# A change to a kernel

A Trainium2 kernel in Tile. Each change is traced through the code before it is run; then its result is given, and at the end why.

## The inputs

From the reference program:

~~~python
D_MODEL = 1024
BATCH = 1
SEQ = 2048
DEPTH = 1
HEAD_DIM = 64
N_ATTN_HEADS = 12
ATTN_WIDTH = N_ATTN_HEADS * HEAD_DIM
N_FOURIER_GROUPS = 4
FOURIER_GROUP_DIM = 64
FOURIER_WIDTH = N_FOURIER_GROUPS * FOURIER_GROUP_DIM
MIX_WIDTH = ATTN_WIDTH + FOURIER_WIDTH
IN_PROJ_WIDTH = 3 * ATTN_WIDTH + FOURIER_WIDTH
DILATED_PATTERNS = ((128, 1), (512, 4), (2048, 16))
N_REL_BUCKETS = 32
REL_MAX_DISTANCE = 1024
D_FF = 2816
CONV_WIDTH = 3
EPS = 1e-6
NEG_INF = -1e30
kernel_name = "hymba_dilated_fnet_convglu_block"
_first_inputs = setup_inputs
_narrow_inputs = setup_inputs
~~~

The reference program's inputs, by name, type and shape:

~~~text
x: float32 [1, 2048, 1024]
norm_mix_gain: float32 [1, 1024]
w_in: float32 [1, 1024, 2560]
attn_out_gain: float32 [1, 768]
rel_bias_table: float32 [32, 12]
fourier_w: float32 [1, 4, 64, 64]
fourier_b: float32 [1, 4, 64]
fourier_out_gain: float32 [1, 256]
w_out: float32 [1, 1024, 1024]
norm_ffn_gain: float32 [1, 1024]
w_gate: float32 [1, 1024, 2816]
w_val: float32 [1, 1024, 2816]
conv_w: float32 [1, 3, 2816]
conv_b: float32 [1, 2816]
w_down: float32 [1, 2816, 1024]
final_norm_gain: float32 [1024]
~~~

## The kernel

This version passes the check below. Parts that the changes do not touch are left out, as marked.

~~~python
import math
from contextlib import ExitStack
import numpy as np
import concourse.bass as bass
import concourse.tile as tile
import concourse.bass_isa as bass_isa
from concourse import mybir
F32 = mybir.dt.float32
F16 = mybir.dt.float16
BF16 = mybir.dt.bfloat16
I32 = mybir.dt.int32
AF = mybir.ActivationFunctionType
OP = mybir.AluOpType
AX = mybir.AxisListType.X
PSUM = bass.MemoryType.PSUM
DRAM = bass.MemoryType.DRAM
S = 2048
D = 1024
# ... lines 19 to 21 left out
KT = D // 128
AW = NH * HD
FW = 256
DFF = 2816
NF = DFF // 128
NK = NF // 2
EPS = 1e-6
# ... lines 29 to 33 left out
R_MIX, R_ATT, R_FOU, R_FFN, R_CW, R_CB = 0, 8, 14, 16, 24, 24 + 3 * NF
N_ROWS = R_CB + NF
def _shape_constants():
# ... lines 37 to 41 left out
    for b, (_, d) in enumerate(BRANCHES):
# ... lines 43 to 59 left out
    hi = tw.astype(np.float16)
    lo = (tw - hi.astype(np.float64)).astype(np.float16)
    dft = np.stack([hi, lo], 0).transpose(3, 2, 1, 0, 4).copy()
# ... lines 63 to 65 left out
    for k, m in enumerate((np.cos(a), np.sin(a))):
# ... lines 67 to 75 left out
def sub(ap, off, dims):
    return bass.AP(tensor=ap.tensor, offset=ap.offset + off, ap=dims)
class Block:
    def __init__(self, tc, io, dbg=None, pairs=NP, stop=None):
        self.tc, self.nc, self.io = tc, tc.nc, io
# ... lines 81 to 84 left out
    def all_max(self, amax, name, n=1):
        t = self.small.tile([128, n], F32, name=name + "_a")
        self.nc.gpsimd.partition_all_reduce(t, amax, 128, bass_isa.ReduceOp.absmax)
        return t
    def pow2(self, amax, up, name, n=1, reduced=False):
        nc, sm = self.nc, self.small
# ... lines 91 to 96 left out
        inv = sm.tile([128, n], F32, name=name + "_i")
        nc.vector.tensor_scalar(inv, p, 2.0 ** -up, None, op0=OP.mult)
        return s, inv
    def split(self, hi, lo, src, scale):
        nc = self.nc
        nc.scalar.activation(hi, src, AF.Copy, scale=scale)
        nc.vector.scalar_tensor_tensor(lo, src, scale, hi, op0=OP.mult, op1=OP.subtract)
    def split_w(self, hi, lo, src, scale):
        nc = self.nc
        nc.vector.tensor_scalar(src, src, scale, None, op0=OP.mult)
        nc.scalar.activation(hi, src, AF.Copy)
        nc.gpsimd.tensor_tensor(lo, src, hi, op=OP.subtract)
# ... lines 109 to 116 stand in the diff
            nc.vector.tensor_scalar(v, v, EPS, None, op0=OP.add)
        y = sm.tile([128, n], F32, name=name + "_y")
        nc.scalar.activation(y, v, AF.Sqrt)
        r = sm.tile([128, n], F32, name=name + "_r")
        nc.vector.reciprocal(r, y)
        t = sm.tile([128, n], F32, name=name + "_t")
        nc.vector.tensor_tensor(t, r, v, op=OP.mult)
        nc.vector.tensor_tensor(t, t, r, op=OP.mult)
        nc.vector.tensor_scalar(t, t, -0.5, 1.5, op0=OP.mult, op1=OP.add)
        nc.vector.tensor_tensor(r, r, t, op=OP.mult)
        return r
    def rsqrt(self, r, v, name):
        nc, sm = self.nc, self.small
        t = sm.tile([128, v.shape[-1]], F32, name=name + "_q")
        tt, ts = nc.vector.tensor_tensor, nc.vector.tensor_scalar
# ... lines 132 to 138 left out
    def mm3(self, out, lh, ll, rh, rl, first, last):
# ... lines 140 to 142 left out
        t.matmul(out, ll, rh, start=False, stop=last)
    def dma(self, dst, src):
        return self.nc.sync.dma_start(dst, src)
    def in_order(self, i0, i1=None):
        last = {}
        for i in self.nc.cur_bb.bb.instructions[i0:i1]:
            if i.engine in last:
                self.tc.add_manual_dep(i, last[i.engine].name, mybir.DependencyInfo(
                    mybir.DependencyClass.NoSync, mybir.DependencyReason.DATA), reason="order")
            last[i.engine] = i
    def run(self):
        tc, nc, io = self.tc, self.nc, self.io
        with ExitStack() as ctx:
            ec = ctx.enter_context
            self.const = ec(tc.tile_pool(name="const", bufs=1))
            self.dram = ec(tc.tile_pool(name="dram", bufs=1, space=DRAM))
            with self.pool("smK", 1) as self.small:
# ... lines 160 to 162 left out
            self.x2_d = self.dram.tile([S, D], F32, name="x2_d")
            self.wst = ec(self.pool("wst", 2))
            with ExitStack() as mid:
                ec = mid.enter_context
                with self.pool("smA", 3) as self.small:
# ... lines 168 to 172 left out
                self.gc = ctx.enter_context(self.pool("ga", 1))
                self.A0 = self.gc.tile([128, 7, 2, 4, 128], F16, name="A0")
                self.small = ec(self.pool("smB", 3))
                self.h2T = ec(self.pool("h2", 1)).tile([128, 2, KT, S], F16, name="h2T")
                self.out_proj()
                if self.stop == "x2":
# ... lines 179 to 181 left out
            with self.pool("smD", 3) as self.small:
                self.down()
    def pool(self, name, bufs, space=None, **kw):
        if space is None:
            return self.tc.tile_pool(name=name, bufs=bufs, reuse_waits="tile", **kw)
        return self.tc.tile_pool(name=name, bufs=bufs, space=space, reuse_waits="tile", **kw)
    def consts(self):
        nc, io, c = self.nc, self.io, self.const
# ... lines 190 to 194 left out
        for r0, n, key, off in ((R_MIX, 8, "norm_mix_gain", 0), (R_ATT, 6, "attn_out_gain", 0),
                                (R_FOU, 2, "fourier_out_gain", 0), (R_FFN, 8, "norm_ffn_gain", 0),
                                (R_CW, 3 * NF, "conv_w", 0), (R_CB, NF, "conv_b", 0)):
            nc.scalar.dma_start(rows[r0:r0 + n], sub(io[key], off, [[128, n], [1, 128]]))
        self.vec = c.tile([128, 128], F32, name="vec")
        with self.tc.tile_pool(name="psc", bufs=1, space=PSUM) as ps:
            t = ps.tile([128, 512], F32, name="t")
            nc.tensor.transpose(t[:, :128], rows, self.eye)
            nc.vector.tensor_copy(self.vec, t[:, :128])
        rp.release()
        vec = self.vec
        gm = c.tile([128, 4], F32, name="gm")
        for j, (a, b) in enumerate(((R_MIX, R_ATT), (R_ATT, R_FOU), (R_FOU, R_FFN), (R_FFN, R_CW))):
            nc.vector.tensor_reduce(gm[:, j:j + 1], vec[:, a:b], axis=AX, op=OP.max, apply_absolute_value=True)
# ... lines 209 to 211 left out
        sm = c.tile([128, 4], F32, name="sm")
# ... lines 213 to 218 left out
        for j, (a, b) in ((0, (R_MIX, R_ATT)), (1, (R_ATT, R_FFN)), (3, (R_FFN, R_CW))):
            nc.vector.tensor_scalar(self.gs[:, a:b], vec[:, a:b], sm[:, j:j + 1], None, op0=OP.mult)
    def load_w(self, src, col, width, row_w, kts, tag, up=13, split_pool=None, name=None):
        nc = self.nc
        st = self.wst.tile([128, kts, width], F32, name="wst_" + tag)
        nc.sync.dma_start(st, sub(src, col, [[row_w, 128], [128 * row_w, kts], [1, width]]))
        am = self.small.tile([128, 1], F32, name="am_" + tag)
        nc.vector.tensor_reduce(am, st.rearrange("p k n -> p (k n)"), axis=AX, op=OP.max, apply_absolute_value=True)
        s, inv = self.pow2(am, up, "w" + tag)
# ... lines 228 to 230 left out
    def to_T(self, rows_of, dst, kt0, kts, gcol, mk, n_t0, n_t):
        nc = self.nc
        for k in range(kts):
# ... lines 234 to 236 left out
            sl = slice(n_t0 * 128, (n_t0 + n_t) * 128)
            self.split(dst[:, 0, kt0 + k, sl], dst[:, 1, kt0 + k, sl], t[:, :n_t * 128],
                       self.gs[:, gcol + k:gcol + k + 1])
    def mixer(self):
        tc, nc, io = self.tc, self.nc, self.io
# ... lines 242 to 244 left out
        with ExitStack() as ctx:
# ... lines 246 to 249 left out
            with self.pool("fu", 1) as fu, self.pool("pv", 1) as pv, self.pool("psS", 1, PSUM) as self.ps:
# ... lines 251 to 272 left out
                with self.pool("fg", 1, side="right") as fg:
                    v1 = self.v_units(pv, 1)
# ... lines 275 to 291 left out
    def bias_vectors(self, bv):
        nc, io, c = self.nc, self.io, self.const
        if True:
# ... lines 295 to 301 left out
            for j in range(3):
                t = self.mmtile()
                sl = slice(j * 384, (j + 1) * 384)
# ... lines 305 to 314 left out
    def x_chunk(self, xr, c):
        nc, io = self.nc, self.io
        rows = []
        for j in range(4):
# ... lines 319 to 321 left out
            sq = xr.tile([128, D], BF16, name="sq", bufs=1)
            ss = self.small.tile([128, 1], F32, name="xss")
# ... lines 324 to 332 left out
    def values(self, pv, wv, j, t2s):
        nc, io, hT = self.nc, self.io, self.hT
        w, inv = wv
# ... lines 336 to 339 left out
        for t2 in t2s:
            o = self.mmtile()
            for a in range(2):
                tok = slice((2 * t2 + a) * 128, (2 * t2 + a + 1) * 128)
# ... lines 344 to 360 left out
    def qk_max(self, i):
        if i == 0:
            self.qk_m = self.small.tile([128, 2], F32, name="am_qk")
        self.nc.vector.tensor_reduce(self.qk_m[:, i:i + 1], self.qk_w[:, i].rearrange("p k n -> p (k n)"), axis=AX, op=OP.max,
                                     apply_absolute_value=True)
        if i:
            self.qk_m = self.all_max(self.qk_m, "wqk", 2)
    def qk_scale(self, p):
        nc, st = self.nc, self.qk_w
        s, inv = self.pow2(self.qk_m, 13, "wqk", 2, reduced=True)
# ... lines 371 to 393 left out
    def qk_units(self, p):
# ... lines 395 to 400 left out
        def part(c, i, k):
            sl = slice(c * 512, (c + 1) * 512)
# ... lines 403 to 408 left out
            hi = qp.tile([128, 512], F16, name="qkh", bufs=2)
            lo = qp.tile([128, 512], F16, name="qkl", bufs=2) if i == 0 else Kl[:, sl]
# ... lines 411 to 435 left out
        self.bias[p, b] = t
# ... lines 437 to 450 left out
    def plan(self, p):
        at = lambda n, fn: self.timers.setdefault(40 * p + n, []).append(fn)
        n = p + 1
        last = n == self.pairs
# ... lines 455 to 492 left out
    def attention(self, hT):
        nc, tc = self.nc, self.tc
        i0 = len(nc.cur_bb.bb.instructions)
        self.timers, self.pipe, self.R0, self.Ro, self.bias, self.vb = {}, [], {}, {}, {}, {}
# ... lines 497 to 504 left out
        for p in range(self.pairs):
# ... lines 506 to 508 left out
            for b in self.order(p):
                for R, groups, fin in self.batches(p, b):
                    for tiles, h, t0, done in groups:
# ... lines 512 to 519 left out
                        if p + 2 == self.pairs and count == 36:
                            assert next(fill, None) is None
                            hT.release()
                            self.wp = tc.alloc_tile_pool(name="wp", bufs=1, side="right", reuse_waits="tile")
# ... lines 524 to 604 left out
    def mixed(self, p, q4, Rs, e, eng, put):
        m = self.merge(p, Rs, e, eng)
        store = lambda: self.rows_dma(m.rearrange("p (t h) r -> p t h r", h=2), self.attn_d, p * 128, AW, 1, 0,
# ... lines 608 to 623 left out
        for pp, tt, dims, tok in parts:
# ... lines 625 to 631 left out
    def group(self, p, h, b, tiles, R, t0):
# ... lines 633 to 636 left out
        hs = slice(h * 64, h * 64 + 64)
# ... lines 638 to 655 left out
        (Tq, Kd, Kl), alpha, bias, vb = self.qk[p], self.al[p], self.bias[p, b], self.vb[p, b]
# ... lines 657 to 710 left out
        nc, sm = self.nc, self.small
# ... lines 712 to 721 left out
        nc, at, sm = self.nc, self.at, self.small
# ... lines 723 to 739 left out
    def fourier_in(self, wf, uT, c):
        sl = slice(c * 512, (c + 1) * 512)
# ... lines 742 to 748 left out
    def channel_map(self, xr):
        nc, io, sm = self.nc, self.io, self.small
# ... lines 751 to 766 left out
        cw = self.fu.tile([128, 2, 2, 2, 128], F16, name="cw")
        self.split(cw[:, 0], cw[:, 1], cwf, s[:, 0:1])
        self.cw, self.cinv = cw, self.const.tile([128, 1], F32, name="cinv")
        nc.vector.tensor_copy(self.cinv, cinv)
    def fourier(self, fp, uT, inv, fill):
        nc, io, sm = self.nc, self.io, self.small
        cw, cinv = self.cw, self.cinv
        self.kap = self.const.tile([128, 4], F32, name="kap")
        kp = self.kap[:, 0:1]
        nc.vector.tensor_tensor(kp, inv, cinv, op=OP.mult)
# ... lines 777 to 782 left out
        X = [G[:, r] for r in range(9)]
        Y = [None] + [G[:, 8 + r] for r in range(1, 8)]
        def residue(r, n):
# ... lines 786 to 789 left out
            tok = slice(r, S - 15 + r, 16)
# ... lines 791 to 799 left out
        A, B = OP.add, OP.subtract
        tt = nc.vector.tensor_tensor
# ... lines 802 to 816 left out
    def dft16(self, fp, X, Y):
        nc, io = self.nc, self.io
        tt = nc.vector.tensor_tensor
        stt = nc.vector.scalar_tensor_tensor
        ts = nc.vector.tensor_scalar
        A, B, M = OP.add, OP.subtract, OP.mult
# ... lines 823 to 831 left out
        tt(X[0], X[0], X[8], op=A)
# ... lines 833 to 843 left out
        def ends(s1, C, Sn):
            put(s1, C, Sn, B)
            put(16 - s1, C, Sn, A)
        tt(a, E[0], E[4], op=A)
        tt(b, E[0], E[4], op=B)
        tt(e, E[1], E[3], op=A)
        tt(f, E[1], E[3], op=B)
        tt(E[0], a, E[2], op=A)
        put(0, E[0], e, A)
        put(8, E[0], e, B)
        tt(a, a, E[2], op=B)
        tt(E[1], Mm[1], Mm[3], op=B)
        ends(4, a, E[1])
        stt(E[1], f, c, b, op0=M, op1=A)
        stt(E[3], f, -c, b, op0=M, op1=A)
        tt(e, Mm[1], Mm[3], op=A)
        stt(a, e, c, Mm[2], op0=M, op1=A)
        stt(b, e, c, Mm[2], op0=M, op1=B)
# ... lines 862 to 864 left out
        stt(g, O[2], c, O[0], op0=M, op1=A)
        stt(h, O[2], -c, O[0], op0=M, op1=A)
        ts(a, O[1], k1, None, op0=M)
        stt(a, O[3], k3, a, op0=M, op1=A)
# ... lines 869 to 871 left out
        tt(C1, g, a, op=A)
        tt(C7, g, a, op=B)
        tt(C3, h, b, op=A)
        tt(C5, h, b, op=B)
        g, h = X[8], X[7]
        stt(g, Pp[2], c, Y4, op0=M, op1=A)
        stt(h, Pp[2], c, Y4, op0=M, op1=B)
        ts(a, Pp[1], k3, None, op0=M)
        stt(a, Pp[3], k1, a, op0=M, op1=A)
        ts(b, Pp[1], k1, None, op0=M)
        stt(b, Pp[3], -k3, b, op0=M, op1=A)
        tt(e, a, g, op=A)
        ends(1, C1, e)
        tt(f, a, g, op=B)
        ends(7, C7, f)
        tt(Y[1], b, h, op=A)
        ends(3, C3, Y[1])
        tt(Y[2], b, h, op=B)
        ends(5, C5, Y[2])
    def out_weights(self, fp):
        nc, io, sm = self.nc, self.io, self.small
# ... lines 893 to 895 left out
        for n in range(2):
            st, am = [], sm.tile([128, 2], F32, name="am_o")
            for i in range(2):
                t = self.wst.tile([128, KT, 256], F32, name="wst_v")
                nc.sync.dma_start(t, sub(io["w_out"], n * 512 + i * 256, [[D, 128], [128 * D, KT], [1, 256]]))
                nc.vector.tensor_reduce(am[:, i:i + 1], t.rearrange("p k n -> p (k n)"), axis=AX, op=OP.max,
                                        apply_absolute_value=True)
                st.append(t)
            nc.vector.tensor_tensor(am[:, 0:1], am[:, 0:1], am[:, 1:2], op=OP.max)
            s, inv = self.pow2(am[:, 0:1], 13, "wo")
# ... lines 906 to 911 left out
    def fourier_out(self):
        nc, io, sm = self.nc, self.io, self.small
# ... lines 914 to 917 left out
        rows, stat = {}, {}
# ... lines 919 to 924 left out
        def squares(g, q):
            if q == 0:
                stat[g] = sm.tile([128, 8], F32, name="fss")
            for i in (2 * q, 2 * q + 1):
                sq = self.wp.tile([128, AW], F32, name="fo", bufs=2)
                nc.scalar.activation(sq[:, :FW], rows[8 * g + i], AF.Square, accum_out=stat[g][:, i:i + 1])
        def norm(g):
            ss = stat[g]
# ... lines 933 to 938 left out
        def scale(g, h):
            for i in range(4 * h, 4 * h + 4):
                t = rows[8 * g + i]
                nc.vector.tensor_scalar(t, t, stat[g][:, i:i + 1], None, op0=OP.mult)
        def turn(c, k):
# ... lines 944 to 948 left out
            sl = slice(c * 512, (c + 1) * 512)
# ... lines 950 to 1002 left out
    def square_rows(self, c):
        self.ss = self.small.tile([128, 4], F32, name="mss")
        for j in range(4):
            sq = self.wp.tile([128, AW], F32, name="fo", bufs=2)
            self.nc.scalar.activation(sq, self.rows[c][j], AF.Square, accum_out=self.ss[:, j:j + 1])
    def scale_rows(self, c):
        nc, sm, ss = self.nc, self.small, self.ss
# ... lines 1010 to 1019 left out
    def out_proj(self):
        tc, nc, io, sm = self.tc, self.nc, self.io, self.small
        with ExitStack() as ctx:
# ... lines 1023 to 1025 left out
            w, mTs, hs = self.wo, self.mTs, {}
            mk = lambda: ps.tile([128, 512], F32, name="tr", bufs=4)
            def project(c, j):
                mT = mTs[c]
                x = op.tile([128, D], F32, name="x2", bufs=2)
                p = op.tile([128, D], F32, name="p2", bufs=2)
                self.tok_dma(x, 4 * c + j, io["x"], D)
                self.tok_dma(p, 4 * c + j, self.p_d, D)
                js = slice(j * 128, (j + 1) * 128)
                for n in range(2):
                    ns = slice(n * 512, (n + 1) * 512)
# ... lines 1037 to 1041 left out
                self.tok_dma(x, 4 * c + j, self.x2_d, D, out=True)
                sq = op.tile([128, D], BF16, name="sq", bufs=1)
                ss = sm.tile([128, 1], F32, name="xss")
                nc.scalar.activation(sq, x, AF.Square, accum_out=ss)
                r = self.rstd(ss, D, "xr")
                h = op.tile([128, D], F32, name="h2", bufs=6)
                nc.vector.tensor_scalar(h, x, r, None, op0=OP.mult)
                hs.setdefault(c, []).append(h)
            def turned(c):
                for k in range(KT):
                    t = mk()
                    for j in range(4):
                        nc.tensor.transpose(t[:, j * 128:(j + 1) * 128], hs[c][j][:, k * 128:(k + 1) * 128], self.eye)
                    cuts = [(slice(0, 512), 512 * c - 64)]
                    if c == 0:
                        cuts = [(slice(0, 64), 0), (slice(64, 128), S - 64), (slice(128, 512), 64)]
                    for sl, t0 in cuts:
                        d = slice(t0, t0 + sl.stop - sl.start)
                        self.split(self.h2T[:, 0, k, d], self.h2T[:, 1, k, d], t[:, sl], self.gs[:, R_FFN + k:R_FFN + k + 1])
# ... lines 1061 to 1078 left out
    def glu(self):
        tc, nc, io = self.tc, self.nc, self.io
        H = S // 2
        self.a_d = self.dram.tile([NF, 128, S], F32, name="a_d")
        self.a_max = self.gc.tile([128, 3, NF], F32, name="a_max")
        nc.vector.memset(self.a_max[:, 2], 0.0)
        self.wmax = self.gc.tile([128, NF], F32, name="wmax")
        self.winv = self.gc.tile([128, NK], F32, name="winv")
        self.wscl = self.gc.tile([128, NK], F32, name="wscl")
        h = self.h2T
        with ExitStack() as ctx:
            ec = ctx.enter_context
            T = ec(self.pool("T", 1, side="right")).tile([128, 3, 2, 4, H], F16, name="T")
            gp = self.gp = ec(self.pool("gp", 1))
            ps = self.psC = ec(self.pool("psC", 1, PSUM))
            B = {"11": h[:, :, 0:4, :H], "12": h[:, :, 0:4, H:], "21": h[:, :, 4:8, :H], "22": h[:, :, 4:8, H:]}
            B.update(T1=T[:, 0], T2=T[:, 1], T3=T[:, 2], T4=B["12"])
            self.A1 = gp.tile([128, 7, 2, 4, 128], F16, name="A1")
            W = [self.W0, self.glu_weights(1, False)]
            def prod(n, a, b, first=True, last=True, again=False, halves=False):
                for cs in ((0,), (1,)) if halves else ((0, 1),):
                    for k in range(4):
                        for (x, y) in ((0, 0), (0, 1), (1, 0)):
                            for c in cs:
                                sl = slice(c * 512, (c + 1) * 512)
                                nc.tensor.matmul(bank[n][:, sl], A[:, a, x, k], B[b][:, y, k, sl],
                                                 start=first and k == 0 and (x, y) == (0, 0),
                                                 stop=last and k == 3 and x == 1, skip_group_check=again)
            A, inv = W[0]
            bank = {n: ps.tile([128, H], F32, name=n) for n in "XYZW"}
            for n, a, b in (("X", 0, 1), ("Z", 3, 2)):
                prod(n, a, "11", last=False)
                prod(n, b, "21", first=False)
            for n, a, b in (("Y", 0, 1), ("W", 3, 2)):
                prod(n, a, "12", last=False)
                prod(n, b, "22", first=False)
            go = ec(self.pool("go", 1))
            gt, val = [go.tile([128, S], F32, name=n) for n in ("gt", "val")]
            with self.pool("tt", 1) as tt:
                self.h_sums(tt, B)
            ga = ec(self.pool("gact", 1))
            for j in range(NF):
                if j:
                    gt, val = [go.tile([128, S], F32, name=n) for n in ("gt", "val")]
                else:
                    for n, d in (("X", gt[:, :H]), ("Y", gt[:, H:]), ("Z", val[:, :H]), ("W", val[:, H:])):
                        nc.scalar.activation(d, bank[n], AF.Copy)
                if j:
                    A, inv = W[j % 2]
                    bank = {n: ps.tile([128, H], F32, name=n) for n in "XYZW"}
                    p1 = ga.tile([128, H], F32, name="p1")
                    add, sub_ = OP.add, OP.subtract
                    tt_ = nc.vector.tensor_tensor
                    end = j == NF - 1
                    u1, u2 = gt[:, H:], val[:, H:]
                    prod("X", 0, "11")
                    nc.scalar.activation(p1, bank["X"], AF.Copy)
# ... lines 1136 to 1162 stand in the diff
                    self.down_first()
    def h_sums(self, tt, B):
        nc = self.nc
        H = S // 2
        v, g = nc.vector.tensor_tensor, nc.gpsimd.tensor_tensor
        A_, S_ = OP.add, OP.subtract
        b = [{n: [B[n][:, y, k] for y in range(2)] for n in B} for k in range(4)]
        def diff(x, y):
            t = tt.tile([128, H], F32, name="t", bufs=3)
            d = tt.tile([128, H], F32, name="d", bufs=2)
# ... lines 1173 to 1176 left out
        def out(dst, t, eng):
            nc.scalar.activation(dst[0], t, AF.Copy)
            eng(dst[1], t, dst[0], op=S_)
        for k in range(4):
            t1 = diff(b[k]["12"], b[k]["11"])
            t = tt.tile([128, H], F32, name="t", bufs=3)
# ... lines 1183 to 1190 left out
    def glu_weights(self, j, plain):
        nc, io, sm = self.nc, self.io, self.small
        f = self.wst.tile([128, KT, 256], F32, name="wst_v").rearrange("p (s k) n -> p s (k n)", s=4)
        for i, key, k0, n in ((0, "w_gate", 0, 8), (2, "w_val", 4, 4), (3, "w_val", 0, 4)):
            nc.sync.dma_start(f[:, i:i + n // 4].rearrange("p s (k n) -> p (s k) n", n=128),
                              sub(io[key], k0 * 128 * DFF + j * 128, [[DFF, 128], [128 * DFF, n], [1, 128]]))
        am = sm.tile([128, 2], F32, name="am_g")
        for i in range(2):
            nc.vector.tensor_reduce(am[:, i:i + 1], f[:, 2 * i:2 * i + 2].rearrange("p s n -> p (s n)"), axis=AX,
                                    op=OP.max, apply_absolute_value=True)
        s, inv = self.pow2(am, 12, "wg", 2)
        nc.vector.tensor_scalar(inv, inv, self.ginv[:, 3:4], None, op0=OP.mult)
        for i in range(2):
            nc.vector.tensor_scalar(f[:, 2 * i:2 * i + 2], f[:, 2 * i:2 * i + 2], s[:, i:i + 1], None, op0=OP.mult)
        A = (self.A1 if j % 2 else self.A0)
# ... lines 1206 to 1208 left out
            g = self.wst.tile([128, KT, 256], F32, name="wst_v").rearrange("p (s k) n -> p s (k n)", s=4)
            tt = nc.vector.tensor_tensor
            tt(g[:, 0], f[:, 3], f[:, 2], op=OP.add)
            tt(g[:, 1], g[:, 0], f[:, 0], op=OP.subtract)
            tt(g[:, 2], f[:, 0], f[:, 3], op=OP.subtract)
            tt(g[:, 3], f[:, 1], g[:, 1], op=OP.subtract)
            self.parts(A[:, :3], f[:, :3])
            self.parts(A[:, 3:], g)
        return A, inv
    def parts(self, dst, src):
# ... lines 1219 to 1253 stand in the diff
        nc.sync.dma_start(st, sub(self.io["w_down"], j * 128 * D, [[D, 128], [1, D]]))
        nc.vector.tensor_reduce(self.wmax[:, j:j + 1], st, axis=AX, op=OP.max, apply_absolute_value=True)
        if j == NF - 1:
            m = self.small.tile([128, NK], F32, name="am_d")
            nc.vector.tensor_tensor(m, self.wmax[:, :NK], self.wmax[:, NK:], op=OP.max)
            s, inv = self.pow2(m, 12, "wd", NK)
            nc.vector.tensor_copy(self.winv, inv)
            nc.vector.tensor_copy(self.wscl, s)
    def down_load(self, k):
        f = self.wst.tile([128, KT, 256], F32, name="wst_v").rearrange("p (s k) n -> p s (k n)", s=4)
        self.dma(f.rearrange("p (i s) n -> p i (s n)", i=2),
                 sub(self.io["w_down"], k * 128 * D, [[D, 128], [NK * 128 * D, 2], [1, D]]))
        return f
    def down_parts(self, k, f, o, b12):
        for d, src in ((o[:, 0], f[:, 0]), (b12, f[:, 1]), (o[:, 1:3], f[:, 2:])):
            if d is None:
                continue
            hi, lo = (d[:, 0], d[:, 1]) if len(d.shape) == 3 else (d[:, :, 0], d[:, :, 1])
            self.split(hi, lo, src, self.wscl[:, k:k + 1])
    def down_sums(self, f, g):
        tt = self.nc.gpsimd.tensor_tensor
# ... lines 1275 to 1278 left out
    def down_first(self):
# ... lines 1280 to 1288 left out
        sm = self.small
        am = sm.tile([128, NF], F32, name="a_m")
        nc.vector.tensor_tensor(am[:, :NF - 1], self.a_max[:, 0, :NF - 1], self.a_max[:, 1, :NF - 1], op=OP.max)
        nc.vector.tensor_tensor(am[:, :NK - 1], am[:, :NK - 1], am[:, NK:NF - 1], op=OP.max)
        _, ap = self.pow2(am[:, :NK], 0, "amx", NK)
        nc.vector.tensor_tensor(ap, ap, self.winv, op=OP.mult)
        r, q = [self.gc.tile([128, n], F32, name=f"a_q{n}") for n in (1, NK)]
        nc.vector.reciprocal(r, self.winv[:, NK - 1:])
        nc.vector.tensor_scalar(q, self.winv, r, None, op0=OP.mult)
        self.a_top, self.a_rel = self.gc.tile([128, 4], F32, name="a_top"), q
        nc.vector.tensor_reduce(self.a_top[:, 3:], ap, axis=AX, op=OP.max)
# ... lines 1300 to 1306 stand in the diff
            ps = ec(self.pool("psD", 1, PSUM))
            bank = lambda: ps.tile([128, 512], F32, name="d", bufs=8)
            half = lambda: dp.tile([128, 512], F32, name="half", bufs=3)
            other = lambda: dp.tile([128, 512], F32, name="other", bufs=2)
            tt, stt = nc.vector.tensor_tensor, nc.vector.scalar_tensor_tensor
            at = {}
            def load_a(k, i):
                at[k, i] = half()
                self.dma(at[k, i], self.a_d[k + NK * i][:, :512])
# ... lines 1316 to 1325 left out
            b12[0] = other().bitcast(F16).rearrange("p (x n) -> p x n", x=2)
            load_a(0, 0)
            load_a(0, 1)
            nc.scalar.activation(b12[0][:, 0], f[:, 1], AF.Copy)
# ... lines 1330 to 1332 left out
            nc.gpsimd.partition_all_reduce(top[:, :3], self.a_max[:, :, NF - 1], 128, bass_isa.ReduceOp.absmax)
            nc.gpsimd.tensor_tensor(b12[0][:, 1], f[:, 1], b12[0][:, 0], op=OP.subtract)
            nc.vector.tensor_reduce(top[:, 0:1], top, axis=AX, op=OP.max)
            top = top[:, 0:1]
            nc.vector.tensor_scalar(top.bitcast(I32), top.bitcast(I32), 0x7F800000, None, op0=OP.bitwise_and)
            C = self.gc.tile([128, 3], F32, name="a_C")
            nc.vector.tensor_scalar(C[:, 0:1].bitcast(I32), top.bitcast(I32), -1, (254 + 12) << 23, op0=OP.mult, op1=OP.add)
            sa = self.gc.tile([128, NK], F32, name="a_s")
            nc.vector.tensor_scalar(sa, self.a_rel, C[:, 0:1], None, op0=OP.mult)
            a = split_a(0, 0)
            w10 = self.winv[:, NK - 1:]
            nc.vector.tensor_scalar(C[:, 1:2], top, w10, 2.0 ** -12, op0=OP.mult, op1=OP.mult)
            nc.vector.tensor_scalar(C[:, 2:3], C[:, 1:2], -1.0, None, op0=OP.mult)
            unit, neg = C[:, 1:2], C[:, 2:3]
            def x_tile(t):
                x = dp.tile([128, D], F32, name="xd", bufs=2)
                self.dma(x, sub(self.x2_d, t * 128 * D, [[D, 128], [1, D]]))
                return x
            def square(xs):
                ss = sm.tile([128, 2], F32, name="xss")
                for i, x in enumerate(xs):
                    nc.scalar.activation(other().bitcast(BF16), x, AF.Square, accum_out=ss[:, i:i + 1])
                return ss
            def scale(ss, xs):
                r = self.rstd(ss, D, "xr")
                for i, x in enumerate(xs):
                    stt(x, x, r[:, i:i + 1], fg, op0=OP.mult, op1=OP.mult)
            def store(ts, xs):
                for t, x in zip(ts, xs):
                    self.dma(sub(io["out"], t * 128 * D, [[D, 128], [1, D]]), x)
            fs2 = {}
            steps = [(t, k) for t in range(4, S // 128, 2) for k in range(NK)]
            def load_f(g):
                f = self.wst.tile([128, KT, 256], F32, name="wst_v").rearrange("p (k s) n -> p k (s n)", k=2)
                fs2[g] = f = f.rearrange("p k (s n) -> p k s n", n=128)
                for i in range(2):
                    t, k = steps[2 * g + i]
                    self.dma(f[:, i, :4].rearrange("p (h s) n -> p h (s n)", h=2),
                             sub(self.a_d, k * 128 * S + t * 128, [[S, 128], [NK * 128 * S, 2], [1, 256]]))
            def sums_f(g):
                a21, a11, a22, a12, s1, s2, s3, s4 = [fs2[g][:, :, i] for i in range(8)]
                v = nc.gpsimd.tensor_tensor
                v(s1, a21, a22, op=OP.add)
                v(s2, s1, a11, op=OP.subtract)
                v(s3, a11, a21, op=OP.subtract)
                v(s4, a12, s2, op=OP.subtract)
            def split_f(n):
                k = steps[n][1]
# ... lines 1381 to 1385 left out
            o = [bank() for _ in range(8)]
            for k in range(NK):
                for i in range(2):
                    if i == 0:
                        nxt = split_a(k, 1)
                    elif k + 1 < NK:
# ... lines 1392 to 1394 left out
                    if k + 1 < NK:
                        load_a(k + 1, i)
                    r = [w[k][:, 1], w[k][:, 2]] if i else [w[k][:, 0], b12[k]]
                    for j in range(8):
                        js = slice((j // 2) * 128, (j // 2 + 1) * 128)
                        self.mm3(o[j], a[:, 0, js], a[:, 1, js], r[j % 2][:, 0], r[j % 2][:, 1],
                                 k == 0 and i == 0, k == NK - 1 and i == 1)
                    a = nxt
                    if i == 0 and k + 1 < NK:
                        b12[k + 1] = other().bitcast(F16).rearrange("p (x n) -> p x n", x=2)
# ... lines 1405 to 1408 left out
                    elif i == 0:
                        load_f(1)
                        sums_f(0)
                        fg = dp.tile([128, 4, 512], F32, name="sums").rearrange("p s n -> p (s n)")[:, :D]
                        self.dma(fg, sub(io["final_norm_gain"], 0, [[0, 128], [1, D]]))
                        x = [x_tile(t) for t in range(2)]
                    elif k + 1 < NK:
                        self.split(w[k + 1][:, 3:, 0], w[k + 1][:, 3:, 1], g, self.wscl[:, k + 1:k + 2])
                        if k + 3 < NK:
                            load_w(k + 3)
                        elif k + 3 == NK + 1:
                            load_f(0)
            def first(n):
                if n == 0:
                    late.extend([half(), half(), half(), other()])
                    for j in range(4):
                        ns = slice((j % 2) * 512, (j % 2 + 1) * 512)
                        y = x[j // 2][:, ns]
                        stt(y, o[j], unit, y, op0=OP.mult, op1=OP.add)
                        nc.scalar.activation(late[j], o[4 + j], AF.Copy, scale=unit)
                elif n == 1:
                    stat[0] = square(x)
                elif n == 2:
# ... lines 1432 to 1507 stand in the diff
    import concourse.bacc as bacc
    from concourse.bass_utils import run_bass_kernel_spmd
    nc = bacc.Bacc("TRN2", target_bir_lowering=False, num_devices=1)
    arrays, io = {}, {}
    named = {n: np.ascontiguousarray(inputs[n]) for n in _INS}
    named.update(_shape_constants())
    for n, a in named.items():
        arrays[n] = a
        io[n] = nc.dram_tensor(n, a.shape, mybir.dt.from_np(a.dtype), kind="ExternalInput").ap()
    io["out"] = nc.dram_tensor("out", (1, S, D), F32, kind="ExternalOutput").ap()
# ... lines 1518 to 1520 left out
~~~

## The check

Each version is built for the chip and then run in the instruction-level simulator with its race detector on. The run must end, and the outputs must be finite and agree with the reference within bounds. A version can fail by a data race, a semaphore race, a deadlock, NaN or inf, wrong values, a read of memory that it has not written, or a refusal by the build. The simulator fills memory that was never written with NaN and refuses most reads of bytes that still belong to an earlier tile. Tile gives a tile its slot at its first write; tiles of one tag take their slots in the order in which the code first writes them, while other ready work may be reordered; a deadlock over slots is found when the kernel is built.

## Change 1, to the kernel above

~~~diff
--- before.py
+++ after.py
@@ -109,8 +109,10 @@
     def rstd(self, ss, dim, name, unit2=None):
         nc, sm = self.nc, self.small
         n = ss.shape[-1]
-        v = sm.tile([128, n], F32, name=name + "_v")
-        if unit2 is None:
+        v = sm.tile([128, n], F32, name=name + "_v") if dim else ss
+        if dim is None:
+            pass
+        elif unit2 is None:
             nc.vector.tensor_scalar(v, ss, 1.0 / dim, EPS, op0=OP.mult, op1=OP.add)
         else:
             nc.vector.tensor_scalar(v, ss, unit2, 1.0 / dim, op0=OP.mult, op1=OP.mult)
@@ -1136,27 +1138,38 @@
                     prod("Y", 4, "T2")
                     tt_(u1, bank["Y"], p1, op=add)
                     prod("X", 1, "21", first=False, again=True)
+                    if end:
+                        self.ordered = len(nc.cur_bb.bb.instructions)
+                        t, cw = ga.tile([128, S], F32, name="act"), self.conv_w(j, inv)
                     nc.scalar.activation(gt[:, :H], bank["X"], AF.Copy)
                     prod("Z", 3, "T1")
                     tt_(u1, bank["Z"], u1, op=add)
+                    if end:
+                        self.gate(j, t, gt, cw, 0, H - 1)
                     prod("W", 6, "22")
                     tt_(u1, bank["W"], u1, op=add)
+                    if end:
+                        self.gate(j, t, gt, cw, H - 1, S)
+                        nc.scalar.activation(t[:, H:], t[:, H:], AF.Copy, scale=inv[:, 1:2])
                     prod("Y", 5, "T3", first=False, again=True)
                     tt_(u2, bank["Y"], p1, op=add)
-                    c22 = p1 if end else u2
                     if end:
-                        tt_(c22, bank["Z"], u2, op=add)
+                        tt_(p1, bank["Z"], u2, op=add)
+                        nc.gpsimd.tensor_tensor(p1, p1, t[:, H:], op=OP.mult)
                     prod("W", 2, "T4", halves=end)
                     if end:
                         for c in range(2):
                             sl = slice(c * 512, (c + 1) * 512)
                             tt_(val[:, sl], u2[:, sl], bank["W"][:, sl], op=sub_)
+                            self.value(j, c, t, val, inv, sl, sl)
+                        self.value(j, 2, None, p1, inv, slice(0, H), slice(H, S))
                     else:
                         tt_(val[:, :H], u2, bank["W"], op=sub_)
-                        tt_(c22, bank["Z"], u2, op=add)
+                        tt_(u2, bank["Z"], u2, op=add)
                 if j + 2 < NF:
                     W[j % 2] = self.glu_weights(j + 2, False)
-                self.glu_act(ga, j, gt, val[:, :H], c22 if j else val[:, H:], inv)
+                if j < NF - 1:
+                    self.glu_act(ga, j, gt, val, inv)
                 for i in range(j + 1 if j else 0, min(j + 2, NF)):
                     self.down_scale(gp, i)
                 if j == NF - 2:
@@ -1219,35 +1232,31 @@
         hi, lo = [dst[:, :, x].rearrange("p s k n -> p s (k n)") for x in range(2)]
         self.nc.scalar.activation(hi, src, AF.Copy)
         self.nc.gpsimd.tensor_tensor(lo, src, hi, op=OP.subtract)
-    def glu_act(self, go, j, gt, v0, v1, inv):
-        nc, sm = self.nc, self.small
-        H = S // 2
-        cw = sm.tile([128, 3], F32, name="cw3")
-        nc.vector.tensor_scalar(cw, self.vec[:, R_CW + j:R_CB:NF], inv[:, 0:1], None, op0=OP.mult)
+    def conv_w(self, j, inv):
+        cw = self.small.tile([128, 3], F32, name="cw3")
+        self.nc.vector.tensor_scalar(cw, self.vec[:, R_CW + j:R_CB:NF], inv[:, 0:1], None, op0=OP.mult)
+        return cw
+    def gate(self, j, t, gt, cw, a, b):
+        nc = self.nc
+        stt = nc.vector.scalar_tensor_tensor
+        nc.scalar.activation(t[:, a:b], gt[:, a:b], AF.Identity, scale=cw[:, 1:2],
+                             bias=self.vec[:, R_CB + j:R_CB + j + 1])
+        a1, b1 = max(a, 1), min(b, S - 1)
+        stt(t[:, a1:b], gt[:, a1 - 1:b - 1], cw[:, 0:1], t[:, a1:b], op0=OP.mult, op1=OP.add)
+        stt(t[:, a:b1], gt[:, a + 1:b1 + 1], cw[:, 2:3], t[:, a:b1], op0=OP.mult, op1=OP.add)
+        nc.scalar.activation(t[:, a:b], t[:, a:b], AF.Silu)
+    def value(self, j, x, t, v, inv, sl, tok):
+        nc = self.nc
+        if t is not None:
+            nc.vector.scalar_tensor_tensor(v[:, sl], v[:, sl], inv[:, 1:2], t[:, tok], op0=OP.mult, op1=OP.mult)
+        nc.vector.tensor_reduce(self.a_max[:, x, j:j + 1], v[:, sl], axis=AX, op=OP.max, apply_absolute_value=True)
+        self.dma(self.a_d[j][:, tok], v[:, sl])
+    def glu_act(self, go, j, gt, val, inv):
         t = go.tile([128, S], F32, name="act")
-        stt = nc.vector.scalar_tensor_tensor
-        if j < NF - 1:
-            nc.scalar.activation(t, gt, AF.Identity, scale=cw[:, 1:2], bias=self.vec[:, R_CB + j:R_CB + j + 1])
-            stt(t[:, 1:], gt[:, :S - 1], cw[:, 0:1], t[:, 1:], op0=OP.mult, op1=OP.add)
-            stt(t[:, :S - 1], gt[:, 1:], cw[:, 2:3], t[:, :S - 1], op0=OP.mult, op1=OP.add)
-            nc.scalar.activation(t, t, AF.Silu)
-            cuts = [(v1, H, 0, H), (v0, 0, 0, H)]
-        else:
-            for a, b in ((0, H - 1), (H - 1, S)):
-                nc.scalar.activation(t[:, a:b], gt[:, a:b], AF.Identity, scale=cw[:, 1:2],
-                                     bias=self.vec[:, R_CB + j:R_CB + j + 1])
-                a1, b1 = max(a, 1), min(b, S - 1)
-                stt(t[:, a1:b], gt[:, a1 - 1:b - 1], cw[:, 0:1], t[:, a1:b], op0=OP.mult, op1=OP.add)
-                stt(t[:, a:b1], gt[:, a + 1:b1 + 1], cw[:, 2:3], t[:, a:b1], op0=OP.mult, op1=OP.add)
-                nc.scalar.activation(t[:, a:b], t[:, a:b], AF.Silu)
-            nc.scalar.activation(t[:, H:], t[:, H:], AF.Copy, scale=inv[:, 1:2])
-            nc.gpsimd.tensor_tensor(v1, v1, t[:, H:], op=OP.mult)
-            cuts = [(v0, 0, 0, 512), (v0, 0, 512, H), (v1, H, 0, H)]
-        for x, (v, t0, a, b) in enumerate(cuts):
-            if j < NF - 1 or t0 == 0:
-                stt(v[:, a:b], v[:, a:b], inv[:, 1:2], t[:, t0 + a:t0 + b], op0=OP.mult, op1=OP.mult)
-            nc.vector.tensor_reduce(self.a_max[:, x, j:j + 1], v[:, a:b], axis=AX, op=OP.max, apply_absolute_value=True)
-            nc.sync.dma_start(self.a_d[j][:, t0 + a:t0 + b], v[:, a:b])
+        self.gate(j, t, gt, self.conv_w(j, inv), 0, S)
+        for x in (1, 0):
+            hs = slice(x * S // 2, (x + 1) * S // 2)
+            self.value(j, x, t, val, inv, hs, hs)
     def down_scale(self, gp, j):
         nc = self.nc
         st = gp.tile([128, D], F32, name="dws")
@@ -1300,7 +1309,6 @@
         nc.vector.tensor_scalar(self.a_top[:, 3:], self.a_top[:, 3:], r, None, op0=OP.mult)
     def down(self):
         tc, nc, io, sm = self.tc, self.nc, self.io, self.small
-        i0 = len(nc.cur_bb.bb.instructions)
         with ExitStack() as ctx:
             ec = ctx.enter_context
             dp = ec(self.pool("dp", 1))
@@ -1432,76 +1440,105 @@
                     scale(stat[0], x)
                 elif n == 3:
                     store((0, 1), x)
+                elif n == 4:
                     x[:] = [x_tile(t) for t in (2, 3)]
-                elif n == 7:
+                elif n == 6:
                     for j in range(4):
                         ns = slice((j % 2) * 512, (j % 2 + 1) * 512)
                         y = x[j // 2][:, ns]
-                        nc.gpsimd.tensor_tensor(y, y, late[j], op=OP.add)
+                        tt(y, y, late[j], op=OP.add)
+                    stat[0] = square(x)
+                elif n == 7:
+                    scale(stat[0], x)
                 elif n == 8:
-                    stat[0] = square(x)
-                elif n == 9:
-                    scale(stat[0], x)
                     store((2, 3), x)
             late, stat = [], {}
             def pair(n, t, x, p):
                 if n == 0:
-                    p1, p6, p7, p5, p3, p2, p4 = p
-                    lo, hi = slice(0, 512), slice(512, 1024)
-                    x2, x1 = x
-                    add = lambda d, u: nc.gpsimd.tensor_tensor(d, d, u, op=OP.add)
-                    onto = lambda d, q, s=unit, v=None: stt(d, q, s, d if v is None else v, op0=OP.mult, op1=OP.add)
-                    u = half()
-                    nc.scalar.activation(u, p1, AF.Copy, scale=unit)
-                    add(x1[:, lo], u)
-                    v = half()
-                    onto(v, p6, unit, u)
-                    add(x1[:, hi], v)
-                    z = half()
-                    onto(z, p7, unit, v)
-                    add(x2[:, hi], z)
-                    add(x2[:, lo], z)
-                    onto(x1[:, hi], p5)
-                    onto(x1[:, hi], p3)
-                    onto(x2[:, hi], p5)
-                    onto(x1[:, lo], p2)
-                    onto(x2[:, lo], p4, neg)
-                elif n == 1:
+                    c[:] = combine(p, [half(), half(), half(), other()])
+                    for i, d in enumerate(c):
+                        y = x[1 - i // 2][:, (i % 2) * 512:(i % 2 + 1) * 512]
+                        nc.gpsimd.tensor_tensor(y, y, d, op=OP.add)
+                elif n == 2:
                     stat[0] = square(x)
-                elif n == 2:
+                elif n == 3:
                     scale(stat[0], x)
-                elif n == 3:
+                elif n == 4:
                     store((t, t + 1), x)
+            c = []
+            def combine(p, d, x=None):
+                p1, p6, p7, p5, p3, p2, p4 = p
+                onto = lambda d, q, v, s=unit: stt(d, q, s, v, op0=OP.mult, op1=OP.add)
+                u, v, z, y = d
+                nc.scalar.activation(u, p1, AF.Copy, scale=unit)
+                onto(v, p6, u)
+                onto(z, p7, v)
+                onto(y, p5, z)
+                onto(v, p5, v)
+                if x is not None:
+                    nc.gpsimd.tensor_tensor(z, z, x, op=OP.add)
+                onto(v, p3, v)
+                onto(u, p2, u)
+                onto(z, p4, z, neg)
+                return [u, v, z, y]
             def last(t, x, p):
-                pair(0, t, x, p)
+                lo, hi = slice(0, 512), slice(512, 1024)
                 x2, x1 = x
-                ss = square((x1, x2))
-                scale(ss, (x1, x2))
-                store((t + 1, t), (x1, x2))
+                p1, p6, p7, p5, p3, p2, p4 = p
+                onto = lambda d, q, v, s=unit: stt(d, q, s, v, op0=OP.mult, op1=OP.add)
+                u, v, z = half(), half(), half()
+                nc.scalar.activation(u, p1, AF.Copy, scale=unit)
+                onto(v, p6, u)
+                add = lambda d, q: nc.gpsimd.tensor_tensor(d, d, q, op=OP.add)
+                add(x1[:, lo], u)
+                onto(z, p7, v)
+                add(x1[:, hi], v)
+                add(x2[:, hi], z)
+                add(x2[:, lo], z)
+                onto(x1[:, hi], p5, x1[:, hi])
+                onto(x1[:, hi], p3, x1[:, hi])
+                onto(x2[:, hi], p5, x2[:, hi])
+                onto(x1[:, lo], p2, x1[:, lo])
+                ss = sm.tile([128, 4], F32, name="xss")
+                sq = other().bitcast(BF16)
+                nc.scalar.activation(sq[:, :512], x2[:, hi], AF.Square, accum_out=ss[:, 1:2])
+                nc.vector.tensor_scalar(ss[:, 1:2], ss[:, 1:2], 1.0 / D, EPS, op0=OP.mult, op1=OP.add)
+                onto(x2[:, lo], p4, x2[:, lo], neg)
+                nc.scalar.activation(sq[:, 512:], x2[:, lo], AF.Square, accum_out=ss[:, 0:1])
+                tt(x2, x2, fg, op=OP.mult)
+                stt(ss[:, 0:1], ss[:, 0:1], 1.0 / D, ss[:, 1:2], op0=OP.mult, op1=OP.add)
+                r = self.rstd(ss[:, 0:1], None, "xr")
+                nc.scalar.activation(x2[:, lo], x2[:, lo], AF.Copy, scale=r)
+                nc.vector.tensor_scalar(x2[:, hi], x2[:, hi], r, None, op0=OP.mult)
+                for sl, q in ((hi, nc.sync), (lo, nc.scalar)):
+                    q.dma_start(sub(io["out"], t * 128 * D + sl.start, [[D, 128], [1, 512]]), x2[:, sl])
+                ss = square([x1])
+                scale(ss, [x1])
+                store([t + 1], [x1])
             prods = ((0, 0), (4, 4), (5, 5), (3, 3), (6, 2), (2, 1), (1, 6))
             ends = first
             for n, (t, k) in enumerate(steps):
+                if n % 2 and n // 2 + 2 < len(steps) // 2:
+                    load_f(n // 2 + 2)
                 if k == 0:
                     ends(0)
                 if n + 1 < len(steps):
                     nxt = split_f(n + 1)
+                if n % 2 == 0 and n // 2 + 1 < len(steps) // 2:
+                    sums_f(n // 2 + 1)
                 if k:
                     ends(k)
-                if n % 2 and n // 2 + 2 < len(steps) // 2:
-                    load_f(n // 2 + 2)
-                if n % 2 == 0 and n // 2 + 1 < len(steps) // 2:
-                    sums_f(n // 2 + 1)
+                if k == (6 if t > 4 else 9):
+                    xs = [x_tile(t + i) for i in range(2)]
                 if k == 0:
                     p = [bank() for _ in range(7)]
                 for i, (l, r) in enumerate(prods):
                     self.mm3(p[i], a[:, l, 0], a[:, l, 1], w[k][:, r, 0], w[k][:, r, 1], k == 0, k == NK - 1)
                 a = nxt
                 if k == NK - 1:
-                    x = [x_tile(t + i) for i in range(2)]
-                if k == NK - 1:
-                    ends = lambda m, t=t, x=x, p=p: pair(m, t, x, p)
-            last(t, x, p)
-        self.in_order(i0)
+                    ends = lambda m, t=t, x=xs, p=p: pair(m, t, x, p)
+            last(t, xs, p)
+        self.in_order(self.ordered)
 _INS = ["x", "norm_mix_gain", "w_in", "attn_out_gain", "rel_bias_table", "fourier_w", "fourier_b", "fourier_out_gain",
         "w_out", "norm_ffn_gain", "w_gate", "w_val", "conv_w", "conv_b", "w_down", "final_norm_gain"]
 def kernel(**inputs):
~~~

### Trace

1. Hunks in order.
- `rstd`: with `dim` None, `v` is `ss` itself and no first op is issued.
- `glu`, last j (21): the `gate` calls move in between the products, and the `value` calls stand behind the last product. Touched are, among others, `act`, `gt`, `p1`, `val`, banks X/Y/Z/W, `a_max` and `a_d`. `self.ordered` records an instruction index.
- `glu_act` is split into `conv_w`, `gate` and `value`.
- `down`: `i0` is removed. `first` is retimed, `pair` uses `combine` with three `half` tiles and one `other`, and `last` is rewritten with `ss` [128,4] and later `square([x1])`.
- Step loop: `load_f` and `sums_f` move, `xs` is loaded at k=9 or 6, and `in_order(self.ordered)` covers more.

2. The gate at j=21. H=1024. `gate(0, H-1)` reads gt[0:1023], then gt[0:1022], then `gt[:, a + 1:b1 + 1]` = gt[1:1024]. All of it is written by `activation(gt[:, :H], bank["X"])` just before. `gate(H-1, S)` starts at gt[1022] and ends at gt[2047]. `u1 = gt[:, H:]` is complete after the `bank["W"]` add, which stands before the call. Its `a:b1` is 1023:2047, reading gt[1024:2048]. The bounds hold.

3. Values at j=21. `u2 = Y + p1`, then `p1 = Z + u2`, then p1 is multiplied by t[H:], which already carries `inv[:, 1:2]`. `value(j, 2, None, p1, ...)` skips the multiply, reduces p1[0:1024] and stores it to a_d[1024:2048]. The two c passes multiply val[0:512] and val[512:1024] by inv and the unscaled half of t. `a_max` columns 0, 1 and 2 at j=21 are all written before `partition_all_reduce(top[:, :3], ...)`. GpSimd touches only SBUF here (p1, t), so that operand is legal.

4. Other j. `for x in (1, 0)` puts the second half's maximum into plane 1 and the first half's into plane 0, the reverse of before. `down_first` takes the max of planes 0 and 1, so the swap is harmless. At j=0, `val` has both halves from Z and W. Later, `u2` is the second half and val[:, :H] is written explicitly.

5. Does the wider `in_order` range create a cycle? Each added edge goes from an instruction to an earlier one on its engine. A cycle then needs a tile whose slot is freed only by a later instruction. For j=21, `range(j + 1, min(j + 2, NF))` is range(22,22), so no `down_scale` follows. `act` and `p1` have one slot each, and the j=20 users all stand earlier. No such tile is visible there.

6. `wst_v` has two slots. At n=1, `load_f(2)` takes group 0's slot; group 0's last reader is `split_f(1)`, issued at n=0. At n=31 (g=15), `load_f(17)` follows `split_f(31)` of n=30. At n=61, `load_f(32)` is the last, since 63//2+2=33 fails the test. `sums_f(g+1)` stands at n=2g, before `split_f(2g+2)` at n=2g+1, and its load was issued at n=2g-1. For g=0, `load_f(1)` comes from the k=10 pass. The order is sound. The body of `split_f` is left out in part.

7. `xd` has two slots. `first` stores tiles 0,1 at k=3, loads 2,3 at k=4, and stores them at k=8; tiles 4,5 load at k=9. `pair` stores at k=4 and the next load is at k=6. Every load follows the store that frees its slots. `xs` exists before the lambda at k=10 binds it.

8. `half` and `other`. `late` holds three halves and one `other` from k=0 to k=6. `square` at k=1 has one `other` left, used twice in turn, which is enough. Under `pair`, the four tiles end with the GpSimd adds at k=0 of that pair, before `square` at k=2. PSUM: 7 of 8 banks are in p; `combine` reads them all before the next seven are written.

9. Is `combine` algebraically the same? u=p1+p2, v=p1+p6+p5+p3, y=p1+p6+p7+p5, taken before z loses p4, and z=p1+p6+p7-p4. Indices i=0,1 go to x[1] lo and hi, and i=2,3 to x[0] lo and hi. The old sums agree. `c` is bound before the first call of `pair`.

10. `last`, the x2 part. `ss` columns 1 and 0 receive accumulator outputs. Column 1 becomes S1/D+EPS and column 0 becomes S0/D+column 1. `rstd(ss[:, 0:1], None, "xr")` has n=1 and reads only column 0. Columns 2 and 3 are never read. The squares precede `tt(x2, x2, fg, ...)`, and the offsets t*128*D plus 512 or 0 match row tile t. The ACT queue may issue the plain DMA.

11. `last`, the x1 part: `ss = square([x1])`. `square` is untouched: `ss = sm.tile([128, 2], F32, name="xss")`, and its loop writes `ss[:, i:i + 1]` for each x. With one x, only i=0 runs, so column 1 of this tile gets no write. Then `scale(ss, [x1])` calls `self.rstd(ss, D, "xr")` with the whole tile. There n = `ss.shape[-1]` = 2, `dim` is 1024, and `nc.vector.tensor_scalar(v, ss, 1.0 / dim, EPS, ...)` reads both columns.

12. Could anything fill column 1? The tile is new, in `smD` under tag `xss` with 3 slots. Earlier users of the slots were other `xss` tiles, whose first two columns were written. So column 1 holds either an earlier tile's bytes or nothing; both are reads the check refuses. Only r[:, 0:1] is used afterwards, so the output value would be right, yet the read itself occurs. Before the change, `last` called `square((x1, x2))`, which filled both columns.

13. Weighing. The read in step 11 happens on every schedule, in the last row tile. No build refusal, cycle or value error appears in the printed lines before it. The forecast is a refused read of the unwritten second column of `xss`, in the `tensor_scalar` of `rstd`.

Verdict before the run: it reads memory that it has not written, or goes out of bounds (chance of passing: 4 in 100).

### Result

The version read memory that it had not written, or went out of bounds.

~~~text
RuntimeError: Attempt to read data for sbuf tensor xss_24138 (id: 2030) accessed memory that's potentially conflicting with
  - xss_23502 (line 1360, 
~~~

## Trying a fix

Steps 11 and 12 found this. `xss_24138` fits the tile of `square([x1])`, with column 1 unwritten; line 1360, quoted for `xss_23502`, is the `xss` allocation in `square`, reached by an earlier call. The message is cut there. The width must follow `xs`.

~~~diff
--- before.py
+++ after.py
@@ -1358,5 +1358,5 @@
                 return x
             def square(xs):
-                ss = sm.tile([128, 2], F32, name="xss")
+                ss = sm.tile([128, len(xs)], F32, name="xss")
                 for i, x in enumerate(xs):
                     nc.scalar.activation(other().bitcast(BF16), x, AF.Square, accum_out=ss[:, i:i + 1])
~~~

With one tile in `xs`, the accumulator writes the only column and `rstd` takes n = 1; pair calls keep two written columns. The 4-column tile in `last` already sets the tag's largest size, and its columns 2 and 3 are never read. The failed read stood close to the kernel's end, so few operations remain that could hide a fault; a wrong value elsewhere would show only now, which is the main risk. Chance of passing: 90 in 100.

The patched version passed the check.

The run confirms that the tile made by `square` was at fault; the patched version was not run on a chip. The patch cures the fault: the accumulator now writes every column that `rstd` reads. It adds no order and gives up no part of the change. Another place to mend is the end of `square`, which could return only the first `len(xs)` columns of its tile.

## Why change 1 failed

The deciding rule is the checker's: most reads of bytes that still belong to an earlier tile are refused, the `tensor_scalar` in `rstd` included, even where the result computed from them is thrown away. Before the change every printed call of `square` passed two tiles, so its loop filled both columns. By the code only the checker objects: each column is computed by itself, and `scale` uses `r[:, i:i + 1]` for i = 0 alone, so the stale column reaches no output.

The trace in hindsight. The forecast was right, and step 11 decided it. Recounted and in agreement with the code: 66 entries and 33 groups of `steps`, the gate bounds 1022, 1023, 1024 and 2047, and the four sums of `combine`. Step 12 left open "either an earlier tile's bytes or nothing"; the message settles it as an earlier tile's. Step 5 on cycles and step 6 on `split_f` rested partly on left-out lines; the patched version keeps those parts and passed, which supports both. No second fault showed.

To carry over. When a helper that makes a fixed-width statistics tile is called with a shorter list, compare the columns its loop writes with the width its consumer takes from `shape[-1]`. A column whose result is discarded still counts as read.
